# A change to a kernel

A Trainium2 kernel in raw Bass. Each change is traced through the code before it is run; then its result is given, and at the end why.

## The inputs

From the reference program:

~~~python
D_MODEL = 1024
BATCH = 1
SEQ = 256
DEPTH = 1
N_META = 16
D_MIX = D_MODEL
D_HYENA = D_MIX // 2
D_HGRN = D_MIX - D_HYENA
HYENA_ORDER = 2
SHORT_CONV = 3
FILTER_EMB = 33
FILTER_BANDS = (FILTER_EMB - 1) // 2
FILTER_HIDDEN = 64
DECAY_TARGET = 1e-2
FAST_DECAY_PCT = 0.3
SLOW_DECAY_PCT = 1.5
HGRN_HEAD_DIM = 128
HGRN_HEADS = D_HGRN // HGRN_HEAD_DIM
CHUNK = 64
N_GROUPS = 8
EXPERTS_PER_GROUP = 8
N_EXPERTS = N_GROUPS * EXPERTS_PER_GROUP
TOP_K = 2
D_EXPERT = D_MODEL // 2
MOE_BLOCK = 128
D_HYENA_PROJ = (HYENA_ORDER + 1) * D_HYENA
D_HGRN_PROJ = 5 * D_HGRN
D_IN_PROJ = D_HYENA_PROJ + D_HGRN_PROJ
EPS = 1e-6
DEPTH_2 = 2
N_MEM = 256
N_BRANCH = 5
BRANCH_WIDTH = D_MODEL // 2
N_HEADS = 4
HEAD_DIM = BRANCH_WIDTH // N_HEADS
SB_BLOCK = 128
GMLP_BLOCK = 128
GM_GROUPS = 4
CONV_WIDTH = 4
ROPE_BASE = 10000.0
_first_inputs = second_inputs
_narrow_inputs = second_inputs
_drawn_inputs = setup_inputs
def setup_inputs(seed=0):
    out = dict(first_inputs(seed))
    for name, value in second_inputs(seed + 1).items():
        if name != "x":
            out[name + "_2"] = value
    return out
def setup_inputs(seed=0):
    import zlib
    import numpy as np
    out = dict(_drawn_inputs(seed))
    spreads = {}
    factors = {'lb_bwd': 4.615,
     'b_fgate_2': 26.088,
     'hgrn_norm': 3.975,
     'filt_freq': 3.375,
     'hyena_norm': 2.772,
     'norm_ffn': 3.011}
    for name, (base, spread) in spreads.items():
        noise = np.random.default_rng([zlib.crc32(name.encode()), seed]).standard_normal(out[name].shape)
        drawn = base * np.exp(spread * noise) if base else spread * noise
        out[name] = jnp.asarray(drawn.astype(out[name].dtype))
    for name, factor in factors.items():
        out[name] = (out[name] * factor).astype(out[name].dtype)
    return out
~~~

## The kernel

This version passes the check below. Parts that the changes do not touch are left out, as marked.

~~~python
import math
from contextlib import ExitStack
import numpy as np
import concourse.bass as bass
from concourse import mybir
F32 = mybir.dt.float32
I32 = mybir.dt.int32
ALU = mybir.AluOpType
ACT = mybir.ActivationFunctionType
AX = mybir.AxisListType.X
P = 128
D = 1024
KD = D // P
SEQ = 256
META = 16
T = META + SEQ
HALF = D // 2
# ... lines 18 to 25 left out
NE, NG, EPG = 64, 8, 8
CAP = 32
GRP = 4
NGRP = NE // GRP
FE = HALF
LAYERS = 2
NH, HD = 4, 128
NC2 = SEQ // CH
NBR = 5
FG = 32
EPS = 1e-6
MAGIC = 12582912.0
TWO_PI_HI = 6.28125
TWO_PI_LO = 2 * math.pi - 6.28125
BIG = 1e30
SCALE = HD ** -0.5
WSLOT = 4096
# ... lines 43 to 48 stand in the diff
               ("ml_v",), ("ml_o",), ("ml_z",), ("rt_q", "rt_k"), ("rt_v",), ("gm_v",), ("rt_z", "gm_u"), ("gm_z",)]
ON_TOKENS = ("mem_v", "sb_v", "ml_v", "rt_v", "gm_v")
MERGE_ORDER = (4, 0, 1, 3, 2)
SHARED_W = 28300
class Pack:
    def __init__(self):
        self.parts, self.at, self.n = [], {}, 0
    def add(self, name, a):
        a = np.asarray(a, np.float32)
        full = np.zeros((P, a.shape[1]), np.float32)
        full[: a.shape[0]] = a
        self.at[name] = (self.n, a.shape[1])
        self.parts.append(full)
        self.n += a.shape[1]
    def array(self):
        return np.ascontiguousarray(np.concatenate(self.parts, axis=1))
def tiles_of(a):
# ... lines 66 to 68 left out
def shape_constants():
    c = Pack()
    i = np.arange(P)
    c.add("ident", np.eye(P))
    c.add("ones", np.ones((P, P)))
# ... lines 74 to 84 left out
    half = HD // 2
    inv = (np.float32(10000.0) ** (-(np.arange(half, dtype=np.float32) / np.float32(half)))).astype(np.float32)
# ... lines 87 to 92 left out
    c.add("slots", np.broadcast_to(np.arange(CAP)[None], (P, CAP)))
    c.add("eight", np.broadcast_to(np.arange(8)[None], (P, 8)))
    c.add("eps", np.full((P, 1), EPS))
# ... lines 96 to 99 left out
    earlier = np.zeros((P, SEQ))
# ... lines 101 to 104 left out
    for at, kt, qs in ((0, 0, np.arange(SEQ)), (SEQ, 1, np.arange(P, SEQ))):
# ... lines 106 to 132 left out
def cols(v):
    v = np.asarray(v)
    return v.reshape(-1, P).T
def first_params(a):
    c = Pack()
    c.add("norm_mix", cols(a["norm_mix"]))
    c.add("norm_ffn", cols(a["norm_ffn"]))
    c.add("norm_final", cols(a["norm_final"]))
    c.add("conv_w", cols(a["conv_w"]))
    c.add("conv_b", cols(a["conv_b"]))
    c.add("skip", cols(a["filt_skip"]))
    c.add("hyena_norm", cols(a["hyena_norm"]))
    c.add("lb", np.concatenate([cols(a["lb_fwd"]), cols(a["lb_bwd"])], axis=1))
    c.add("hgrn_norm", cols(a["hgrn_norm"]))
# ... lines 147 to 150 left out
def layer_params(a, l):
    c = Pack()
    c.add("norm_pre", cols(a["norm_pre_2"][l]))
    c.add("norm_post", cols(a["norm_post_2"][l]))
    c.add("mem_norm", cols(a["mem_norm_2"][l]))
    c.add("conv_q", cols(a["conv_q_2"][l]))
    c.add("conv_k", cols(a["conv_k_2"][l]))
# ... lines 158 to 160 left out
class Chain:
    def __init__(self, eng, sem):
        self.eng, self.sem, self.base, self.n = eng, sem, 0, 0
# ... lines 164 to 171 left out
    def end_turn(self, per):
        assert self.n == per, (self.sem, self.n)
class Layout:
    def __init__(self, arena, at=0):
        self.arena, self.at = arena, at
    def take(self, *dims):
        n = int(np.prod(dims))
        v = self.arena[:, self.at:self.at + n]
        self.at += n
        if len(dims) == 2:
            v = v.rearrange("p (a b) -> p a b", b=dims[1])
        elif len(dims) == 3:
            v = v.rearrange("p (a b c) -> p a b c", b=dims[1], c=dims[2])
        return v
def norm_squares(act, src, squares, done):
    act.activation(squares, src, ACT.Square).then_inc(done, 1)
def norm_sum(pe, ones, squares, n, out, done):
    for k in range(n):
        last = pe.matmul(out, ones, squares[:, k, :], start=(k == 0), stop=(k == n - 1))
    last.then_inc(done, 1)
def norm_rstd(act, chain, out, total, width, eps, done):
    chain.link(act.activation(out, total, ACT.Ln, bias=eps, scale=1.0 / width))
    act.activation(out, out, ACT.Exp, scale=-0.5).then_inc(done, 1)
def build_program(nc, d, spot):
    with ExitStack() as ctx:
        named = {}
        def sem(name):
            if name not in named:
                named[name] = nc.alloc_semaphore(name)
            return named[name]
        ring = ctx.enter_context(nc.sbuf_tensor("ring", [P, RING, WSLOT], F32))
        arena = ctx.enter_context(nc.sbuf_tensor("arena", [P, SHARED_W], F32))
        rounds = ctx.enter_context(nc.sbuf_tensor("rounds", [P, 2], I32))
        pos_i = ctx.enter_context(nc.sbuf_tensor("pos_i", [P, SEQ], I32))
        ps = ctx.enter_context(nc.psum_tensor("ps", [P, 8, 512], F32))
        lay = Layout(arena)
# ... lines 208 to 224 left out
        ident, ones, eps = C("ident"), C("ones"), C("eps")
        m1 = Layout(arena, free_at)
# ... lines 227 to 230 left out
        assert m1.at <= SHARED_W, m1.at
        scratch = ring[:, RING1:RING, :].rearrange("p a b -> p (a b)")
# ... lines 233 to 236 left out
        assert m2.at <= 2 * WSLOT
# ... lines 238 to 248 left out
        assert m3.at <= HG * TP
        JOB_AT, STEP_OF, JOB_ENDS, at = {}, {}, [], 0
# ... lines 251 to 257 left out
        MERGE_AT = at
        for _ in range(PAIRS // 2):
            at += 4
            JOB_ENDS.append(at)
        OUT_AT = at
        for _ in range(2):
            at += 4
            JOB_ENDS.append(at)
        JOBS = at
        NU = len(JOB_ENDS)
        assert JOBS % 2 == 0 and NU % RING2 == 0
        def job(name, i):
            return JOB_AT[name] + i * STEP_OF[name]
        ly = Layout(arena, free_at)
        w_if = ly.take(KD, FG + 4)
        y_all = ly.take(NBR, 4, SEQ)
# ... lines 274 to 279 stand in the diff
        xa_s = ly.take(8, 4)
        gm_st, gm_mv, gm_x = ly.take(2, 8), ly.take(2, 2), ly.take(2, P)
        rt_q, rt_k, rt_v = ly.take(4, SEQ), ly.take(4, SEQ), ly.take(2, HALF)
        r_mem = ly.at
        mem_t = ly.take(KD, SEQ)
        ml_qk = arena[:, r_mem:r_mem + 8 * SEQ]
# ... lines 286 to 294 stand in the diff
        gm_u, gm_v = la.take(4, SEQ), la.take(2, HALF)
        assert ly.at <= SHARED_W, (ly.at, SHARED_W)
        spare = ring[:, RING2:RING, :].rearrange("p a b -> p (a b)")
        lw = Layout(spare)
        sb_q, sb_k, sb_v = lw.take(4, SEQ), lw.take(4, SEQ), lw.take(2, HALF)
        sb_z, sb_sp, sb_w = lw.take(2, 3 * P), lw.take(3 * P), lw.take(3 * P)
        keyneg = lw.take(3 * P)
        r_three = lw.at
        lw = Layout(spare)
        wide = lw.take(8, SEQ + 4)
        wide_flat = spare[:, 0:8 * SEQ]
        ml_v = lw.take(2, HALF)
        ml_o = lw.take(4, SEQ)
        assert lw.at <= r_three
        lw = Layout(spare)
        hn_sq, hn_r = lw.take(4, SEQ), lw.take(4, SEQ)
# ... lines 311 to 319 left out
        assert lw.at <= (RING - RING2) * WSLOT
# ... lines 321 to 327 left out
        assert lw.at <= (RING - RING2) * WSLOT
# ... lines 329 to 333 left out
        def P2(l, name, i=0, rows=P, row=0):
            at, w = spot["layer"][name]
            return param2[row:row + rows, bass.ds(l * w_param2 + at + i, 1)]
# ... lines 337 to 348 left out
        def layers_sync(sp):
            with sp.Fori(0, LAYERS) as l:
                w2 = d["w_layers"]
                for u in range(NU):
                    s = u % RING2
                    before = JOB_ENDS[u - RING2] if u >= RING2 else JOB_ENDS[NU - RING2 + u] - JOBS
                    job_done(sp, l, before - 1)
                    width = 3072 if len(UNIT_AT) <= u < len(UNIT_AT) + PAIRS // 2 else WSLOT
                    sp.dma_start(ring[:, s, 0:width], w2[bass.ds(l * NU + u, 1), :, 0:width].rearrange("a p n -> (a p) n")).then_inc(sem(f"w3_in{s}"), 16)
            out = d["out"].rearrange("(k p) t -> p k t", p=P)
            for k in range(0, KD, 2):
                sp.wait_ge(sem("x_out"), LAYERS * KD + k + 2)
                sp.dma_start(out[:, k:k + 2, :], x_tok[:, k:k + 2, :]).then_inc(sem("out"), 16)
            sp.wait_ge(sem("out"), 16 * KD // 2)
        def layers_pe(pe):
            pe.sem_inc(sem("job"), JOBS)
            pe.sem_inc(sem("job_out0"), JOBS // 2)
            pe.sem_inc(sem("job_out1"), JOBS // 2)
            pe.sem_inc(sem("x_out"), KD)
            with pe.Fori(0, LAYERS) as l:
# ... lines 369 to 372 left out
                def strip(name, s, lhs=an):
# ... lines 374 to 376 left out
                    t = ring[:, u % RING2, :].rearrange("p (s k m) -> p s k m", s=4, k=KD)
# ... lines 378 to 384 left out
                def on_tokens(name, m, lhs=an):
# ... lines 386 to 388 left out
                    t = ring[:, u % RING2, :].rearrange("p (s k m) -> p s k m", s=4, k=KD)
# ... lines 390 to 394 left out
                def project(name, lhs=an):
                    for i in range(2 if name in ON_TOKENS else 4):
                        (on_tokens if name in ON_TOKENS else strip)(name, i, lhs)
                for k in range(KD):
                    w("sq_pre", KD, k + 1)
                    last = pe.matmul(ps[:, 3, 0:SEQ], ones, an[:, k, :], start=(k == 0), stop=(k == KD - 1))
# ... lines 401 to 419 left out
                for hd in range(NH):
# ... lines 421 to 426 left out
                    pe.matmul(bank[:, P:SEQ], ones, sb_sp[:, SEQ:3 * P], start=False, stop=True, skip_group_check=True).then_inc(sem("sr_ps"), 1)
# ... lines 428 to 445 left out
                for hd in range(NH):
# ... lines 447 to 452 left out
                    for st in range(2):
                        for mt in range(2):
                            last = pe.transpose(ps[:, 4 + hd % 2, mt * SEQ + st * P:mt * SEQ + (st + 1) * P],
                                                xa_l[:, hd % 2, st, mt * P:(mt + 1) * P], ident)
# ... lines 457 to 467 left out
                for k in range(KD):
                    last = pe.matmul(ps[0:FG + 4, 2, 0:SEQ], w_if[:, k, :], an[:, k, :], start=(k == 0), stop=(k == KD - 1))
# ... lines 470 to 473 left out
                for tt in range(2):
                    last = pe.matmul(ps[:, 3, 4 * tt:4 * tt + 4], ml_g[0:4, 0, tt * P:(tt + 1) * P], ident[0:4, 0:4], start=True, stop=True)
# ... lines 476 to 494 left out
                for hd in range(NH):
# ... lines 496 to 502 left out
                    causal_sum(ps[:, 4 + hd % 2, SEQ:2 * SEQ], lambda kt: ones, ml_w[:, hd % 2, :]).then_inc(sem("mo_ps"), 1)
# ... lines 504 to 515 left out
                for i, src in enumerate((rt_q, rt_q, rt_k, rt_k)):
                    pe.matmul(ps[:, 2 + i, :], C("rot"), xr(src[:, 2 * (i % 2):2 * (i % 2) + 2, :]), start=True, stop=True).then_inc(sem("rr_ps"), 1)
# ... lines 518 to 547 left out
                for p in range(PAIRS):
# ... lines 549 to 552 left out
                    t = ring[:, u % RING2, (p % 2) * 1536:(p % 2 + 1) * 1536].rearrange("p (k m) -> p k m", m=P)
                    j = MERGE_AT + 2 * p
                    evacuated(pe, l, j - 2)
                    for k in range(KD):
                        last = pe.matmul(ps[:, j % 2, 0:SEQ], t[:, k, :], an[:, k, :], start=(k == 0), stop=(k == KD - 1))
# ... lines 558 to 565 left out
                for i in range(KD + 1):
                    if i < KD:
# ... lines 568 to 570 left out
                        t = ring[:, u % RING2, :].rearrange("p (s k m) -> p s k m", s=4, k=KD)
# ... lines 572 to 578 left out
                    if i >= 1:
                        w("post_sq", KD, i)
                        last = pe.matmul(ps[:, 2, 0:SEQ], ones, post_sq[:, i - 1, :], start=(i == 1), stop=(i == KD))
                last.then_inc(sem("ss_post"), 1)
        def layers_act(act):
# ... lines 584 to 586 left out
            with act.Fori(0, LAYERS) as l:
# ... lines 588 to 591 left out
                def take(name, i, dst, scale=None):
                    j = job(name, i)
                    job_done(act, l, j)
                    src = ps[:, j % 2, :] if name in ON_TOKENS else ps[:, j % 2, 0:SEQ]
                    ins = act.mul(dst, src, scale) if scale else act.copy(dst, src)
                    ins.then_inc(sem(f"job_out{j % 2}"), 1)
# ... lines 598 to 601 left out
                for k in range(KD):
                    w("x_out", KD, k + 1)
                    act.activation(an[:, k, :], x_tok[:, k, :], ACT.Square).then_inc(sem("sq_pre"), 1)
                for dst, name in ((w_if, "w_if"), (gm_ws, "gm_ws")):
                    act.dma_start(xr(dst), d[name][bass.ds(l, 1)].rearrange("a p n -> (a p) n")).then_inc(sem("in_layer"), 16)
                act.dma_start(late, d["late"]).then_inc(sem("in_layer"), 16)
                act.dma_start(xr(gm_rows), d["gm_rows"][bass.ds(l, 1), :].rearrange("a n -> (a n)").partition_broadcast(P)).then_inc(sem("in_rows"), 16)
                w("ss_pre", 1, 1)
                norm_rstd(act, lc, rstd[:, 0:SEQ], ps[:, 3, 0:SEQ], D, eps, sem("pre_r"))
# ... lines 611 to 616 left out
                def sb_softplus(hd):
# ... lines 618 to 624 left out
                    act.activation(sb_sp, sb_sp, ACT.Ln, bias=ones[:, 0:1]).then_inc(sem("sb_ln"), 1)
# ... lines 626 to 657 left out
                link(act.activation(wide_flat, wide_flat, ACT.Ln, bias=ones[:, 0:1]))
# ... lines 659 to 662 left out
                act.activation(ml_g[0:4, 2, :], ml_g[0:4, 2, :], ACT.Ln, bias=ones[0:4, 0:1]).then_inc(sem("mg_l"), 1)
# ... lines 664 to 689 left out
                def head_rstd(tag, at):
                    w(f"{tag}_var", 1, 1)
                    link(act.activation(xr(hn_r), ps[:, at:at + 2, :].rearrange("p a b -> p (a b)"), ACT.Ln, bias=eps))
# ... lines 693 to 711 left out
                link(act.activation(gm_mv[:, :, 1], gm_mv[:, :, 1], ACT.Ln, bias=eps))
# ... lines 713 to 730 left out
                norm_rstd(act, lc, rstd[:, 0:SEQ], ps[:, 2, 0:SEQ], D, eps, sem("post_r"))
                lc.end_turn(per)
        def layers_dve(dve):
            vc = Chain(dve, sem("dve_layer_chain"))
            link, tick = vc.link, vc.tick
            link(dve.tensor_scalar(mean_of, ones, 1.0 / P, None, ALU.mult))
            start, per = vc.n, DVE_LINKS
            with dve.Fori(0, LAYERS) as l:
# ... lines 739 to 752 left out
                for k in range(KD):
                    dve.scalar_tensor_tensor(an[:, k, :], x_tok[:, k, :], P2(l, "norm_pre", k), rstd[:, 0:SEQ], ALU.mult, ALU.mult).then_inc(sem("pre_n"), 1)
                link(dve.tensor_scalar(keyneg, C("keymask"), BIG, -BIG, ALU.mult, ALU.add))
                for k in range(KD):
                    dve.scalar_tensor_tensor(mem_t[:, k, :], mem_raw[:, k, :], P2(l, "mem_norm", k), hn_mem, ALU.mult, ALU.mult).then_inc(sem("mem_n"), 1)
# ... lines 758 to 868 left out
                def head_scale(src, tag, y, done):
                    w(f"{tag}_r", 1, 1)
                    link(dve.tensor_tensor(xr(src), xr(src), xr(hn_r), ALU.mult))
                    dve.tensor_tensor(xr(y), xr(y), xr(src), ALU.mult).then_inc(sem(done), 1)
                w("ml_h", NH, NH)
                head_scale(ml_q, "mlh", y_all[:, 1], "ml_y")
                for i, src in enumerate((rt_q, rt_q, rt_k, rt_k)):
                    s = src[:, 2 * (i % 2):2 * (i % 2) + 2, :]
# ... lines 877 to 949 left out
        assert m1.at <= SHARED_W, m1.at
# ... lines 951 to 954 left out
        assert m4.at <= 3 * 4 * HALF
        m5 = Layout(ring[:, RING1 - 2:RING1, :].rearrange("p a b -> p (a b)"))
# ... lines 957 to 959 left out
        assert m5.at <= 2 * WSLOT
# ... lines 961 to 963 left out
        decay = m6.take(2, NCH)
        head_sq, hyena_sq = a[:, 0:4, :], a[:, 4:8, :]
        assert m6.at <= 2 * WSLOT
        e1 = Layout(arena, free_at)
        xn = e1.take(2, D)
        router = e1.take(KD, NG + NE)
        logits = e1.take(2, NG + NE)
        pick = e1.take(2, NE)
        slot_of = e1.take(2, NE)
        chosen = e1.take(2, NE)
        small = e1.take(24, 16)
        onehot = e1.take(2, P)
        weighted = e1.take(2, P)
        xg = e1.take(KD, P)
        back = e1.take(SEQ)
        gate_e = e1.take(FE)
# ... lines 980 to 986 stand in the diff
            return v.rearrange("p a b -> p (a b)")
        block_one = ExitStack()
        block = block_one.enter_context(nc.Block())
        def job_evacuated(eng, j):
            eng.wait_ge(sem(f"strip_out{j % 2}"), j // 2 + 1)
        def strip_at(j):
            return ps[:, j % 2, 0:T]
        @block.sync
        def _(sp):
            sp.dma_start(const, d["const"]).then_inc(sem("in_const"), 16)
            sp.dma_start(param1, d["param1"]).then_inc(sem("in_param1"), 16)
            for l in range(LAYERS):
                sp.dma_start(param2[:, l * w_param2:(l + 1) * w_param2], d["param2"][l]).then_inc(sem("in_param2"), 16)
            sp.dma_start(pos_i[:, :], d["positions"].partition_broadcast(P)).then_inc(sem("in_pos"), 16)
            sp.dma_start(feat[0:33, 0:T], d["features"][0:33, 0:T]).then_inc(sem("in_feat"), 16)
            sp.dma_start(fw1[0:33, :], d["filt_w1"]).then_inc(sem("in_feat"), 16)
            sp.dma_start(fw2[0:64, :], d["filt_w2"]).then_inc(sem("in_feat"), 16)
            sp.dma_start(xr(h), d["h"]).then_inc(sem("in_h"), 16)
            sp.dma_start(fw3[0:64, :, :], d["filt_w3"].rearrange("k (a b) -> k a b", b=HALF)).then_inc(sem("in_w3"), 16)
            sp.dma_start(xr(window), d["features"][:, T:T + 3 * HALF]).then_inc(sem("in_w3"), 16)
            sp.dma_start(four.rearrange("p a b c -> p (a b c)"), d["fourier"]).then_inc(sem("in_four"), 16)
            for u in range(10):
# ... lines 1009 to 1027 stand in the diff
            def strip(j, unit, s, rhs, n):
                if j % 4 == 0:
                    pe.wait_ge(sem(f"w1_in{unit % RING1}"), 16 * (unit // RING1 + 1))
                if j >= 2:
                    job_evacuated(pe, j - 2)
                w = ring[:, unit % RING1, :].rearrange("p (s k m) -> p s k m", s=4, k=KD)
                for k in range(KD):
                    last = pe.matmul(ps[:, j % 2, 0:n], w[:, s, k, :], rhs(k), start=(k == 0), stop=(k == KD - 1))
                last.then_inc(sem("strip"), 1)
            pe.wait_ge(sem("in_feat"), 48)
            pe.matmul(ps[0:64, 2, 0:T], fw1[0:33, :], zT[0:33, :], start=True, stop=True).then_inc(sem("hid"), 1)
            pe.wait_ge(sem("sq_mix"), 1)
            pe.wait_ge(sem("in_const"), 16)
            norm_sum(pe, ones, a, KD, ps[:, 3, 0:T], sem("ss_mix"))
            pe.wait_ge(sem("hid_act"), 1)
            pe.matmul(ps[0:64, 2, 0:T], fw2[0:64, :], hid[0:64, :], start=True, stop=True).then_inc(sem("hid"), 1)
            pe.wait_ge(sem("hid_act"), 2)
            pe.wait_ge(sem("in_w3"), 32)
            n = 0
            for tt in range(3):
                for c in range(4):
                    if n >= 4:
                        pe.wait_ge(sem("filt"), n - 3)
                    pe.matmul(ps[0:TW[tt], 4 + n % 4, :], hid[0:64, tt * P:tt * P + TW[tt]], fw3[0:64, c, :],
# ... lines 1052 to 1059 left out
            for o in range(2):
                for part, basis in ((0, cosm), (1, sinm)):
                    for ft in range(3):
# ... lines 1063 to 1066 left out
                        for tt in range(3):
                            last = pe.matmul(ps[0:TW[ft], 4 + n % 4, :], basis[0:TW[tt], tt, ft * P:ft * P + TW[ft]],
                                             filt[0:TW[tt], tt, 2 * part + o, :], start=(tt == 0), stop=(tt == 2))
# ... lines 1070 to 1073 left out
            def conv_stage(n):
                o, k = n // 8, n % 8
                if k == 0:
# ... lines 1077 to 1079 left out
                    for tt in range(3):
                        if tt == 2:
                            pe.wait_ge(sem("zt"), 3 * o + 1)
                        for c in range(4):
                            last = pe.transpose(ps[0:TW[tt], 2 + tt % 2, c * P:(c + 1) * P], conv[:, c, tt * P:tt * P + TW[tt]], ident)
                        last.then_inc(sem("zt_ps"), 1)
                elif k < 4:
# ... lines 1087 to 1090 left out
                    for part, basis in ((0, cosm), (1, sinm)):
                        for tt in range(3):
                            last = pe.matmul(ps[0:TW[ft], 4 + part, :], basis[0:TW[tt], tt, ft * P:ft * P + TW[ft]],
                                             zt[0:TW[tt], tt, :], start=(tt == 0), stop=(tt == 2))
# ... lines 1095 to 1105 left out
            for c in range(NCH):
# ... lines 1107 to 1112 left out
                for hd in range(NH):
                    last = pe.transpose(ps[0:CH, 6 + c % 2, hd * P:(hd + 1) * P], hg[:, 12 + hd, c * CH:(c + 1) * CH], ident)
# ... lines 1115 to 1117 left out
            def head_sum(hd):
                pe.wait_ge(sem("sq_head"), hd + 1)
                pe.matmul(ps[:, HEAD_BANKS[hd], 0:T], ones, head_sq[:, hd, :], start=True, stop=True).then_inc(sem("ss_head"), 1)
            job_evacuated(pe, HY + HG - 2)
            job_evacuated(pe, HY + HG - 1)
            for it in range(2 * NH):
# ... lines 1124 to 1136 left out
                for i in range(NCH - 1):
                    c = i + bwd
                    last = pe.transpose(ps[0:CH, 7, i * P:(i + 1) * P], f_kd[:, b, c * CH:(c + 1) * CH], ident)
# ... lines 1140 to 1157 left out
                    last = pe.matmul(ps[:, out, c * CH:(c + 1) * CH], vt[0:CH, c, hd * P:(hd + 1) * P],
                                     sc_m[0:CH, b, c * CH:(c + 1) * CH], start=(c == 0 and not bwd), stop=False, skip_group_check=True)
                    if c != (NCH - 1 if bwd else 0):
                        i = c if bwd else c - 1
                        last = pe.matmul(ps[:, out, c * CH:(c + 1) * CH], states[:, b, i * P:(i + 1) * P],
                                         f_qe[:, b, c * CH:(c + 1) * CH], start=False, stop=False, skip_group_check=True)
                last.then_inc(sem("scan_ps"), 1)
                if 3 * it + 5 < 16:
                    conv_stage(3 * it + 5)
                if it == 6:
                    pe.wait_ge(sem("sq_hy"), 1)
                    norm_sum(pe, ones, hyena_sq, 4, ps[:, 4, 0:T], sem("ss_hy"))
                    head_sum(0)
                    head_sum(1)
                if it == 7:
                    head_sum(2)
# ... lines 1174 to 1180 stand in the diff
            pe.sem_inc(sem("unit_free"), 2)
            norm_sum(pe, ones, a[:, :, 0:SEQ], KD, ps[:, 2, 0:SEQ], sem("ss_ffn"))
            pe.wait_ge(sem("normed_ffn"), KD)
            pe.wait_ge(sem("in_router"), 16)
            for tt in range(2):
                for k in range(KD):
                    last = pe.matmul(ps[:, 7, tt * (NG + NE):(tt + 1) * (NG + NE)], a[:, k, tt * P:(tt + 1) * P], router[:, k, :],
                                     start=(k == 0), stop=(k == KD - 1))
            last.then_inc(sem("logits_ps"), 1)
            n = 0
            for tt in range(2):
                for k in range(KD):
                    if n >= 4:
                        pe.wait_ge(sem("xn"), n - 3)
                    pe.transpose(ps[:, 3 + n % 4, 0:P], a[:, k, tt * P:(tt + 1) * P], ident).then_inc(sem("xn_ps"), 1)
                    n += 1
            pe.wait_ge(sem("chosen"), 1)
            pe.matmul(ps[:, 7, 0:NE], C("before"), chosen[:, 0, :], start=True, stop=True)
            pe.matmul(ps[:, 7, NE:2 * NE], ones, chosen[:, 0, :], start=True, stop=False)
# ... lines 1200 to 1250 stand in the diff
        def _(act):
            ac = Chain(act, sem("act_chain"))
            act.preload_act_table_set(LN_EXP)
            act.wait_ge(sem("in_h"), 16)
            norm_squares(act, xr(h), xr(a), sem("sq_mix"))
            act.wait_ge(sem("in_const"), 16)
            act.wait_ge(sem("ss_mix"), 1)
            norm_rstd(act, ac, rstd, ps[:, 3, 0:T], D, eps, sem("rstd_mix"))
            for i in range(2):
                act.wait_ge(sem("hid_arg"), i + 1)
                act.activation(hid[0:64, :], hid[0:64, :], ACT.Sin).then_inc(sem("hid_act"), 1)
            for j in range(HY + HG):
                if j == 4:
                    for n in range(12):
                        o, part, ft = n // 6, n // 3 % 2, n % 3
                        act.wait_ge(sem("spectrum_ps"), n + 1)
# ... lines 1267 to 1290 left out
            def head_rstd(hd):
                act.wait_ge(sem("ss_head"), hd + 1)
                norm_rstd(act, ac, head_sq[:, hd, :], ps[:, HEAD_BANKS[hd], 0:T], P, eps, sem("rstd_head"))
            for step in range(2 * NH + 1):
# ... lines 1295 to 1303 left out
                if step == 8:
                    act.wait_ge(sem("ss_hy"), 1)
                    norm_rstd(act, ac, rstd, ps[:, 4, 0:T], HALF, eps, sem("rstd_hy"))
# ... lines 1307 to 1319 left out
                    act.wait_ge(sem("z"), 12)
                    act.activation(hyena_sq, conv[:, 0:4, :], ACT.Square).then_inc(sem("sq_hy"), 1)
            head_squares(NH - 1)
            head_rstd(NH - 2)
            head_rstd(NH - 1)
            act.wait_ge(sem("strip_out0"), 20)
            act.wait_ge(sem("strip_out1"), 20)
            act.dma_start(xr(router), d["router"]).then_inc(sem("in_router"), 16)
            act.dma_start(xr(mem_raw), d["mem"]).then_inc(sem("in_mem"), 16)
            norm_squares(act, x_tok, an, sem("sq_ffn"))
            act.wait_ge(sem("ss_ffn"), 1)
            norm_rstd(act, ac, rstd[:, 0:SEQ], ps[:, 2, 0:SEQ], D, eps, sem("rstd_ffn"))
            for n in range(2 * KD):
                act.wait_ge(sem("xn_ps"), n + 1)
                act.copy(xn[:, n // KD, (n % KD) * P:(n % KD + 1) * P], ps[:, 3 + n % 4, 0:P]).then_inc(sem("xn"), 1)
            act.wait_ge(sem("route_arg"), 1)
# ... lines 1336 to 1342 stand in the diff
                with act.Fori(0, NGRP) as g:
# ... lines 1344 to 1357 stand in the diff
        def _(dve):
            vc = Chain(dve, sem("dve_chain"))
            link, tick = vc.link, vc.tick
            dve.memset(padded[:, :, 0:1], 0.0)
            dve.memset(padded[:, :, T + 1:T + 2], 0.0).then_inc(sem("edges"), 1)
            dve.wait_ge(sem("in_param1"), 16)
            for i in range(2):
                dve.wait_ge(sem("hid"), i + 1)
                ph, wr = hid[0:64, :], wrap[0:64, :]
                link(dve.tensor_scalar(ph, ps[0:64, 2, 0:T], P1(f"filt_b{i + 1}", rows=64), P1("filt_freq", rows=64), ALU.add, ALU.mult))
                link(dve.tensor_scalar(wr, ph, 0.5 / math.pi, MAGIC, ALU.mult, ALU.add))
                link(dve.tensor_scalar(wr, wr, -MAGIC, None, ALU.add))
                link(dve.scalar_tensor_tensor(ph, wr, -TWO_PI_HI, ph, ALU.mult, ALU.add))
                link(dve.scalar_tensor_tensor(ph, wr, -TWO_PI_LO, ph, ALU.mult, ALU.add))
                dve.tensor_scalar(ph, ph, math.pi * (1 - 1e-7), -math.pi * (1 - 1e-7), ALU.min, ALU.max).then_inc(sem("hid_arg"), 1)
                if i == 0:
# ... lines 1374 to 1379 left out
            for tt in range(3):
                for c in range(4):
                    dve.wait_ge(sem("filt_ps"), n + 1)
                    dve.tensor_tensor(filt[0:TW[tt], tt, c, :], ps[0:TW[tt], 4 + n % 4, :], window[0:TW[tt], tt, :], ALU.mult).then_inc(sem("filt"), 1)
# ... lines 1384 to 1416 left out
            for j in range(HY + HG):
                if j < HY:
                    job_evacuated(dve, j)
                    src = padded[:, j % 4, :]
                    y = conv[:, j, :]
                    link(dve.tensor_scalar(y, src[:, 0:T], P1("conv_w", j), P1("conv_b", j), ALU.mult, ALU.add))
                    link(dve.scalar_tensor_tensor(y, src[:, 1:T + 1], P1("conv_w", HY + j), y, ALU.mult, ALU.add))
                    dve.scalar_tensor_tensor(y, src[:, 2:T + 2], P1("conv_w", 2 * HY + j), y, ALU.mult, ALU.add).then_inc(sem("convolved"), 1)
# ... lines 1425 to 1438 left out
            def conv_stage(n):
                o, k = n // 8, n % 8
                if k == 0:
                    for tt in range(3):
                        dve.wait_ge(sem("zt_ps"), 3 * o + tt + 1)
                        dve.tensor_copy(zt[0:TW[tt], tt, :], ps[0:TW[tt], 2 + tt % 2, :]).then_inc(sem("zt"), 1)
# ... lines 1445 to 1548 left out
            for k in range(KD):
                dve.scalar_tensor_tensor(an[:, k, :], x_tok[:, k, :], P1("norm_ffn", k), rstd[:, 0:SEQ], ALU.mult, ALU.mult).then_inc(sem("normed_ffn"), 1)
# ... lines 1551 to 1564 left out
            dve.wait_ge(sem("logits_ps"), 1)
# ... lines 1566 to 1571 left out
            for tt in range(2):
                (link if tt else tick)(dve.tensor_reduce(e_sel[:, tt, :], pick[:, tt, :].rearrange("p (g e) -> p e g", g=NG), AX, ALU.add))
# ... lines 1574 to 1577 left out
            def spread(out, per_expert):
                for tt in range(2):
                    ins = dve.tensor_tensor(out[:, tt, :].rearrange("p (g e) -> p g e", g=NG), g_hot[:, tt, :].unsqueeze(2).to_broadcast([P, NG, EPG]),
                                            per_expert[:, tt, :].unsqueeze(1).to_broadcast([P, NG, EPG]), ALU.mult)
                    (link if tt else tick)(ins)
# ... lines 1583 to 1599 left out
            link(dve.tensor_scalar(first[:, 0, :], first[:, 0, :], 1.0 / CAP, 0.5 - 0.5 / CAP, ALU.mult, ALU.add))
# ... lines 1601 to 1603 left out
            n_rounds = dve.value_load(rounds[0:1, 0:1], min_val=1, max_val=SEQ // CAP)
            mc = Chain(dve, sem("expert_chain"))
            per = 4
            slots = C("slots").unsqueeze(1).to_broadcast([P, GRP, CAP])
            with dve.Fori(0, n_rounds) as r:
                with dve.Fori(0, NGRP) as g:
                    it = dve.snap(r * NGRP + g)
                    mc.turn(it, per, 0)
                    for tt in range(2):
                        mc.tick(dve.tensor_tensor(onehot[:, tt, :].rearrange("p (e s) -> p e s", e=GRP), slots,
                                                  slot_of[:, tt, bass.ds(g * GRP, GRP)].unsqueeze(2).to_broadcast([P, GRP, CAP]), ALU.is_equal))
                    dve.wait_ge(mc.sem, mc.base + mc.n)
                    for tt in range(2):
                        ins = dve.tensor_tensor(weighted[:, tt, :].rearrange("p (e s) -> p e s", e=GRP), onehot[:, tt, :].rearrange("p (e s) -> p e s", e=GRP),
                                                pick[:, tt, bass.ds(g * GRP, GRP)].unsqueeze(2).to_broadcast([P, GRP, CAP]), ALU.mult)
                    ins.then_inc(sem("onehot"), 1)
                    dve.wait_ge(sem("gather_ps"), it + 1)
                    for j in range(2):
                        dve.tensor_copy(xr(xg[:, 4 * j:4 * j + 4, :]), ps[:, 4 + j, :]).then_inc(sem("xg"), 1)
                    dve.wait_ge(sem("gate_exp"), it + 1)
                    mc.link(dve.tensor_scalar(gate_e, gate_e, 1.0, None, ALU.add))
# ... lines 1625 to 1633 stand in the diff
                    dve.wait_ge(sem("scatter_ps"), it + 1)
                    for k in range(0, KD, 2):
                        dve.tensor_tensor(x_tok[:, k:k + 2, :], x_tok[:, k:k + 2, :], ps[:, 4 + k // 2, :].rearrange("p (k t) -> p k t", k=2),
                                          ALU.add).then_inc(sem("scattered"), 1)
                    dve.wait_ge(sem("scattered"), it * 4 + 4)
                    mc.end_turn(per)
                dve.tensor_scalar(xr(slot_of), xr(slot_of), -float(CAP), None, ALU.add).then_inc(sem("round_end"), 1)
                dve.wait_ge(sem("round_end"), r + 1)
            dve.nop().then_inc(sem("experts_done"), 1)
            dve.wait_ge(sem("ss_final"), 1)
            dve.wait_ge(sem("rstd_final"), 1)
            for k in range(KD):
                dve.scalar_tensor_tensor(x_tok[:, k, :], x_tok[:, k, :], P1("norm_final", k), rstd[:, 0:SEQ], ALU.mult, ALU.mult).then_inc(sem("x_final"), 1)
        block_one.close()
        nc.clear_and_free_semaphores(list(named.values()))
        named.clear()
        nc.all_engine_barrier()
        with nc.Block() as block:
            @block.sync
            def _(sp):
                layers_sync(sp)
# ... lines 1655 to 1663 left out
INPUTS = ["const", "fourier", "features", "param1", "filt_w1", "filt_w2", "filt_w3", "h", "w_first", "router",
          "w_experts", "positions", "mem", "w_layers", "param2", "late", "w_if", "gm_ws", "gm_rows"]
# ... lines 1666 to 1669 left out
def units(s):
    return s.reshape(-1, 4, P, KD * P).transpose(0, 2, 1, 3).reshape(-1, P, WSLOT)
def expert_units(gate, up, down):
    out = np.empty((NGRP, 12, P, WSLOT), np.float32)
    for i, w in enumerate((gate, up)):
        out[:, 4 * i:4 * i + 4] = np.asarray(w).reshape(NGRP, GRP, 4, 2, P, FE).transpose(0, 2, 4, 3, 1, 5).reshape(NGRP, 4, P, WSLOT)
    out[:, 8:] = np.asarray(down).reshape(NGRP, GRP, 4, P, D).transpose(0, 2, 3, 1, 4).reshape(NGRP, 4, P, WSLOT)
    return out.reshape(NGRP * 12, P, WSLOT)
def layout(a):
# ... lines 1679 to 1686 left out
    router = np.concatenate([a["w_router_group"][0], a["w_router_expert"][0].reshape(D, NE)], axis=1)
    out["router"] = router.reshape(KD, P, NG + NE).transpose(1, 0, 2).reshape(P, -1)
    out["w_experts"] = expert_units(a["w_gate"][0], a["w_up"][0], a["w_down"][0])
# ... lines 1690 to 1703 left out
    for l in range(LAYERS):
# ... lines 1705 to 1714 left out
        pair = np.concatenate([gate, up], axis=3)[list(MERGE_ORDER)].transpose(1, 0, 2, 3).reshape(-1, 2, P, 1536).transpose(0, 2, 1, 3).reshape(-1, P, 3072)
        parts.append(np.concatenate([pair, np.zeros((len(pair), P, WSLOT - 3072), np.float32)], axis=2))
# ... lines 1717 to 1721 left out
    w_if = np.zeros((LAYERS, D, FG + 4), np.float32)
# ... lines 1723 to 1727 left out
def kernel(**inputs):
# ... lines 1729 to 1737 left out
    d["out"] = nc.dram_tensor("out", (D, SEQ), F32, kind="ExternalOutput").ap()
    build_program(nc, d, spot)
    r = run_bass_kernel_spmd(nc, [send], core_ids=[0])
    return r.results[0]["out"].T.reshape(1, SEQ, D)
~~~

## The check

Each version is built for the chip and then run in the instruction-level simulator with its race detector on. The run must end, and the outputs must be finite and agree with the reference within bounds. A version can fail by a data race, a semaphore race, a deadlock, NaN or inf, wrong values, a read of memory that it has not written, or a refusal by the build. The simulator fills memory that was never written with NaN and refuses most reads of bytes that still belong to an earlier tile.

## Change 1, to the kernel above

~~~diff
--- before.py
+++ after.py
@@ -43,6 +43,8 @@
 LN_EXP = "natural_log_exp_and_others"
 RING = 6
 RING1 = 4
+DEEP = 8
+DEEP_SLOTS = (2, 3, 4, 5, 6, 7, 0, 1)
 HEAD_BANKS = (2, 3, 5, 7)
 RING2 = 3
 UNIT_GROUPS = [("sb_q",), ("sb_k",), ("sb_v",), ("sb_z",), ("mem_k", "xa_q"), ("mem_v",), ("xa_z",), ("ml_q", "ml_k"),
@@ -274,6 +276,9 @@
         esig = ly.take(2, SEQ)
         gm_ws = ly.take(4, P)
         gm_rows = ly.take(3, HALF)
+        ly_mem_at = ly.at
+        mem_raw, hn_mem = ly.take(KD, SEQ), ly.take(SEQ)
+        ly_mem_end = ly.at
         mean_of = ly.take(P)
         n_lc = sum(w for _, w in spot["late"].values())
         late = ly.take(n_lc)
@@ -286,9 +291,7 @@
         la = Layout(arena, r_mem)
         ml_q, ml_k = la.take(4, SEQ), la.take(4, SEQ)
         r_two = ly.at
-        mem_sq = ly.take(KD, SEQ)
-        mem_raw = ly.take(KD, SEQ)
-        hn_mem = ly.take(SEQ)
+        ly.take(KD, SEQ)
         la = Layout(arena, r_two)
         xa_l, xa_t = la.take(2, 2, SEQ), la.take(2, 2, SEQ)
         la = Layout(arena, r_two)
@@ -980,7 +983,11 @@
         mid = e1.take(FE)
         mid_t = e1.take(FE // P, P)
         y_slot = e1.take(D)
-        assert e1.at <= SHARED_W
+        more_at = SHARED_W - (DEEP - RING) * WSLOT
+        assert e1.at <= ly_mem_at and ly_mem_end <= more_at, (e1.at, ly_mem_at, ly_mem_end, more_at)
+        def deep_slot(n):
+            q = DEEP_SLOTS[n % DEEP]
+            return ring[:, q, :] if q < RING else arena[:, more_at + (q - RING) * WSLOT:more_at + (q - RING + 1) * WSLOT]
         x_tok = h[:, :, META:T]
         an = a[:, :, 0:SEQ]
         def xr(v):
@@ -1009,19 +1016,18 @@
                 if u >= RING1:
                     sp.wait_ge(sem("strip"), 4 * (u - RING1 + 1))
                 sp.dma_start(ring[:, u % RING1, :], d["w_first"][u]).then_inc(sem(f"w1_in{u % RING1}"), 16)
-            def expert_unit(v, g, free):
-                s = (v + 2) % RING
-                sp.wait_ge(sem("unit_free"), free + v + 1)
-                src = d["w_experts"][bass.ds(g * 12 + v, 1), :, :].rearrange("a p n -> (a p) n")
-                sp.dma_start(ring[:, s, :], src).then_inc(sem(f"w2_in{s}"), 16)
-            for v in range(12):
-                expert_unit(v, 0, 0)
+            def expert_unit(n, g, free):
+                sp.wait_ge(sem("unit_free"), free + n + 1)
+                src = d["w_experts"][bass.ds(g * 24 + n, 1), :, :].rearrange("a p n -> (a p) n")
+                sp.dma_start(deep_slot(n), src).then_inc(sem(f"w2_in{n % DEEP}"), 16)
+            for n in range(24):
+                expert_unit(n, 0, 0)
             sp.wait_ge(sem("rounds"), 1)
             n_rounds = sp.value_load(rounds[0:1, 0:1], min_val=1, max_val=SEQ // CAP)
-            with sp.Fori(1, n_rounds * NGRP) as it:
-                g = sp.snap(it % NGRP)
-                for v in range(12):
-                    expert_unit(v, g, it * 12)
+            with sp.Fori(1, n_rounds * (NGRP // 2)) as it:
+                g = sp.snap(it % (NGRP // 2))
+                for n in range(24):
+                    expert_unit(n, g, it * 24)
             sp.wait_ge(sem("in_param2"), 16 * LAYERS)
         @block.tensor
         def _(pe):
@@ -1174,7 +1180,7 @@
             head_sum(NH - 1)
             pe.wait_ge(sem("mixed_hg"), NH)
             pe.wait_ge(sem("mixed_hy"), NH)
-            pe.sem_inc(sem("unit_free"), 4)
+            pe.sem_inc(sem("unit_free"), DEEP - 2)
             for j in range(HY + HG, HY + HG + KD):
                 strip(j, j // 4, j % 4, lambda k: conv[:, k, META:T] if k < 4 else hg[:, k - 4, TP - SEQ:TP], SEQ)
             pe.wait_ge(sem("sq_ffn"), 1)
@@ -1200,51 +1206,53 @@
             pe.matmul(ps[:, 7, NE:2 * NE], C("before"), chosen[:, 1, :], start=False, stop=True)
             pe.matmul(ps[:, 7, 2 * NE:3 * NE], ones, chosen[:, 0, :], start=True, stop=False)
             pe.matmul(ps[:, 7, 2 * NE:3 * NE], ones, chosen[:, 1, :], start=False, stop=True).then_inc(sem("slots_ps"), 1)
+            pe.wait_ge(sem("sq_mem"), 1)
+            norm_sum(pe, ones, an, KD, ps[:, 1, 0:SEQ], sem("ss_mem"))
             pe.wait_ge(sem("rounds"), 1)
             n_rounds = pe.value_load(rounds[0:1, 0:1], min_val=1, max_val=SEQ // CAP)
             with pe.Fori(0, n_rounds) as r:
-                with pe.Fori(0, NGRP) as g:
-                    it = pe.snap(r * NGRP + g)
-                    pe.wait_ge(sem("onehot"), it + 1)
-                    for k in range(KD):
+                with pe.Fori(0, NGRP // 2) as g:
+                    pair = pe.snap(r * (NGRP // 2) + g)
+                    for half in range(2):
+                        it = pe.snap(pair * 2 + half)
+                        pe.wait_ge(sem("onehot"), it + 1)
+                        for k in range(KD):
+                            for tt in range(2):
+                                last = pe.matmul(ps[:, 4 + k // 4, (k % 4) * P:(k % 4 + 1) * P], xn[:, tt, k * P:(k + 1) * P],
+                                                 onehot[:, tt, :], start=(tt == 0), stop=(tt == 1))
+                        last.then_inc(sem("gather_ps"), 1)
                         for tt in range(2):
-                            last = pe.matmul(ps[:, 4 + k // 4, (k % 4) * P:(k % 4 + 1) * P], xn[:, tt, k * P:(k + 1) * P],
-                                             onehot[:, tt, :], start=(tt == 0), stop=(tt == 1))
-                    last.then_inc(sem("gather_ps"), 1)
-                    for tt in range(2):
-                        last = pe.transpose(ps[:, 7, tt * P:(tt + 1) * P], weighted[:, tt, :], ident)
-                    last.then_inc(sem("back_ps"), 1)
-                    pe.wait_ge(sem("xg"), 2 * it + 2)
-                    for v in range(8):
-                        s = (v + 2) % RING
-                        pe.wait_ge(sem(f"w2_in{s}"), it * 32 + (v // RING + 1) * 16)
-                        w = ring[:, s, :].rearrange("p (k e n) -> p k e n", k=2, n=FE)
-                        for k in range(2):
-                            for e in range(GRP):
-                                last = pe.matmul(ps[CAP * e:CAP * (e + 1), v // 4, :], xg[:, (v % 4) * 2 + k, CAP * e:CAP * (e + 1)],
-                                                 w[:, k, e, :], start=(v % 4 == 0 and k == 0), stop=(v % 4 == 3 and k == 1))
-                        last.then_inc(sem("unit_free"), 1)
-                    pe.wait_ge(sem("mid"), it + 1)
-                    for c in range(FE // P):
-                        last = pe.transpose(ps[:, 6, c * P:(c + 1) * P], mid[:, c * P:(c + 1) * P], ident)
-                    last.then_inc(sem("mid_ps"), 1)
-                    pe.wait_ge(sem("mid_t"), it + 1)
-                    for v in range(8, 12):
-                        s = (v + 2) % RING
-                        pe.wait_ge(sem(f"w2_in{s}"), it * 32 + (v // RING + 1) * 16)
-                        w = ring[:, s, :].rearrange("p (e n) -> p e n", n=D)
-                        for half in range(2):
-                            for e in range(GRP):
-                                last = pe.matmul(ps[CAP * e:CAP * (e + 1), 2 + half, :], mid_t[:, v - 8, CAP * e:CAP * (e + 1)],
-                                                 w[:, e, half * 512:(half + 1) * 512], start=(v == 8), stop=(v == 11))
-                        last.then_inc(sem("unit_free"), 1)
-                    pe.wait_ge(sem("y_slot"), 2 * it + 2)
-                    for k in range(KD):
-                        last = pe.matmul(ps[:, 4 + k // 2, (k % 2) * SEQ:(k % 2 + 1) * SEQ], y_slot[:, k * P:(k + 1) * P], back,
-                                         start=True, stop=True)
-                    last.then_inc(sem("scatter_ps"), 1)
-            pe.wait_ge(sem("sq_mem"), 1)
-            norm_sum(pe, ones, mem_sq, KD, ps[:, 1, 0:SEQ], sem("ss_mem"))
+                            last = pe.transpose(ps[:, 7, tt * P:(tt + 1) * P], weighted[:, tt, :], ident)
+                        last.then_inc(sem("back_ps"), 1)
+                        pe.wait_ge(sem("xg"), 2 * it + 2)
+                        for v in range(8):
+                            n = half * 12 + v
+                            pe.wait_ge(sem(f"w2_in{n % DEEP}"), pair * 48 + (n // DEEP + 1) * 16)
+                            w = deep_slot(n).rearrange("p (k e n) -> p k e n", k=2, n=FE)
+                            for k in range(2):
+                                for e in range(GRP):
+                                    last = pe.matmul(ps[CAP * e:CAP * (e + 1), v // 4, :], xg[:, (v % 4) * 2 + k, CAP * e:CAP * (e + 1)],
+                                                     w[:, k, e, :], start=(v % 4 == 0 and k == 0), stop=(v % 4 == 3 and k == 1))
+                            last.then_inc(sem("unit_free"), 1)
+                        pe.wait_ge(sem("mid"), it + 1)
+                        for c in range(FE // P):
+                            last = pe.transpose(ps[:, 6, c * P:(c + 1) * P], mid[:, c * P:(c + 1) * P], ident)
+                        last.then_inc(sem("mid_ps"), 1)
+                        pe.wait_ge(sem("mid_t"), it + 1)
+                        for v in range(8, 12):
+                            n = half * 12 + v
+                            pe.wait_ge(sem(f"w2_in{n % DEEP}"), pair * 48 + (n // DEEP + 1) * 16)
+                            w = deep_slot(n).rearrange("p (e n) -> p e n", n=D)
+                            for cols in range(2):
+                                for e in range(GRP):
+                                    last = pe.matmul(ps[CAP * e:CAP * (e + 1), 2 + cols, :], mid_t[:, v - 8, CAP * e:CAP * (e + 1)],
+                                                     w[:, e, cols * 512:(cols + 1) * 512], start=(v == 8), stop=(v == 11))
+                            last.then_inc(sem("unit_free"), 1)
+                        pe.wait_ge(sem("y_slot"), 2 * it + 2)
+                        for k in range(KD):
+                            last = pe.matmul(ps[:, 4 + k // 2, (k % 2) * SEQ:(k % 2 + 1) * SEQ], y_slot[:, k * P:(k + 1) * P], back,
+                                             start=True, stop=True)
+                        last.then_inc(sem("scatter_ps"), 1)
             pe.wait_ge(sem("sq_final"), 1)
             norm_sum(pe, ones, an, KD, ps[:, 0, 0:SEQ], sem("ss_final"))
         @block.scalar
@@ -1336,7 +1344,10 @@
             act.activation(small[:, 4:6, 0:8], small[:, 4:6, 0:8], ACT.Exp).then_inc(sem("route_exp"), 1)
             act.activation(small[:, 14:16, 0:1], small[:, 14:16, 0:1], ACT.Exp).then_inc(sem("route_exp"), 1)
             act.wait_ge(sem("in_mem"), 16)
-            norm_squares(act, mem_raw, mem_sq, sem("sq_mem"))
+            act.wait_ge(sem("logits_ps"), 1)
+            norm_squares(act, mem_raw, an, sem("sq_mem"))
+            act.wait_ge(sem("ss_mem"), 1)
+            norm_rstd(act, ac, hn_mem, ps[:, 1, 0:SEQ], D, eps, sem("rstd_mem"))
             act.wait_ge(sem("rounds"), 1)
             n_rounds = act.value_load(rounds[0:1, 0:1], min_val=1, max_val=SEQ // CAP)
             with act.Fori(0, n_rounds) as r:
@@ -1344,14 +1355,12 @@
                     it = act.snap(r * NGRP + g)
                     act.wait_ge(sem("back_ps"), it + 1)
                     act.copy(back, ps[:, 7, 0:SEQ]).then_inc(sem("back"), 1)
-                    act.wait_ge(sem("unit_free"), it * 12 + 6 + 4)
+                    act.wait_ge(sem("unit_free"), it * 12 + DEEP + 4)
                     act.activation(gate_e, ps[:, 0, :], ACT.Exp, scale=-1.0).then_inc(sem("gate_exp"), 1)
                     act.wait_ge(sem("mid_ps"), it + 1)
                     act.copy(xr(mid_t), ps[:, 6, :]).then_inc(sem("mid_t"), 1)
             act.wait_ge(sem("experts_done"), 1)
             norm_squares(act, x_tok, an, sem("sq_final"))
-            act.wait_ge(sem("ss_mem"), 1)
-            norm_rstd(act, ac, hn_mem, ps[:, 1, 0:SEQ], D, eps, sem("rstd_mem"))
             act.wait_ge(sem("ss_final"), 1)
             norm_rstd(act, ac, rstd[:, 0:SEQ], ps[:, 0, 0:SEQ], D, eps, sem("rstd_final"))
         @block.vector
@@ -1625,9 +1634,9 @@
                     mc.link(dve.reciprocal(gate_e, gate_e))
                     dve.tensor_tensor(gate_e, ps[:, 0, :], gate_e, ALU.mult).then_inc(sem("gated"), 1)
                     dve.wait_ge(sem("gated"), it + 1)
-                    dve.wait_ge(sem("unit_free"), it * 12 + 6 + 8)
+                    dve.wait_ge(sem("unit_free"), it * 12 + DEEP + 8)
                     dve.tensor_tensor(mid, gate_e, ps[:, 1, :], ALU.mult).then_inc(sem("mid"), 1)
-                    dve.wait_ge(sem("unit_free"), it * 12 + 6 + 12)
+                    dve.wait_ge(sem("unit_free"), it * 12 + DEEP + 12)
                     for half in range(2):
                         dve.tensor_copy(y_slot[:, half * 512:(half + 1) * 512], ps[:, 2 + half, :]).then_inc(sem("y_slot"), 1)
                     dve.wait_ge(sem("back"), it + 1)
~~~

### Trace

1. The diff, in order.
   - Constants `DEEP = 8` and `DEEP_SLOTS`.
   - `mem_raw` and `hn_mem` move up in layout `ly`, between `ly_mem_at` and `ly_mem_end`. `mem_sq` goes, and a nameless `ly.take(KD, SEQ)` stands in its place.
   - `more_at`, an assert and `deep_slot`: two more weight slots at the top of `arena`.
   - Sync: `expert_unit` counts n = 0..23 over a pair of groups, with semaphores `w2_in0..7`.
   - PE: `unit_free` gains `DEEP - 2`. The memory norm's sum moves ahead of the expert loop and reads `an` into bank 1. The loop runs over pairs and halves.
   - ACT: the squares of `mem_raw` go to `an`, and `norm_rstd` for `hn_mem` moves ahead of the loop, reading bank 1. The `unit_free` threshold uses `DEEP`.
   - DVE: two thresholds use `DEEP`.

2. Slots. `n % 8` = 0..3 gives ring 2, 3, 4, 5; 4 and 5 give arena slots 6 and 7; 6 and 7 give ring 0 and 1. `more_at` = 28300 - 2*4096 = 20108, so slot 6 is 20108..24203 and slot 7 is 24204..28299, inside the arena. Ring 0 and 1 last hold `w_first` units 8 and 9 (8 % 4 = 0, 9 % 4 = 1). Those are freed by `pe.sem_inc(sem("unit_free"), 2)`, which stands after the last strips and the wait on `sq_ffn`. ACT issues that square after `strip_out0` and `strip_out1` reach 20, so n = 6 (needs 7) cannot start before the strips are evacuated. This closes.

3. Credits and arrivals. Before the loop `unit_free` totals 6 + 2 = 8. Unit n waits for `free + n + 1`: n = 0 needs 1, n = 7 needs 8, n = 8 needs 9, which is the first `then_inc` of the loop, on the unit in the same slot. Pair 1 has `free` = 24, so its n = 0 needs 25 = 8 + 17: seventeen units consumed, the last being n = 16, which is in the same slot. Each slot is filled three times per pair, 48 in all. For n = 23 PE waits for `pair * 48 + 48` on `w2_in7`; for n = 0 of pair 1 it waits for 64 on `w2_in0`. Only one fill of a slot is in flight at a time, because the next waits for consumption. The counts close.

4. Thresholds. ACT waits `it * 12 + DEEP + 4`: at it = 0 that is 12, four gate units consumed. DVE waits 16 and 20, eight and twelve units. At the last group of one round, it = 15, they are 192, 196 and 200; PE's total is 8 + 16*12 = 200. The sync queue runs `n_rounds * 8` trips counting the peeled one, 24 units each, the same total of 192 per round. No hang here.

5. Do the arena slots overwrite live data? Units 4 and 5 may land once `unit_free` is 6, after `mixed_hg` and `mixed_hy`, while strips 32 to 39 still read `conv` and `hg`. Whether those two reach past column 20108 rests on lines 208 to 236, which are left out. The printed assert compares only `e1`, `ly_mem` and `more_at`. This stays undecided.

6. `mem_raw` is loaded by ACT's queue after both `strip_out` waits, and the assert `e1.at <= ly_mem_at and ly_mem_end <= more_at` keeps it off the router buffers and the weight slots. `wait_ge(sem("in_mem"), 16)` precedes the square. Closed as far as printed.

7. Is `an` free when the squares overwrite it? Its readers are the logit matmuls and the sixteen transposes. ACT waits for `xn_ps` up to 16 in its copy loop and the diff adds `act.wait_ge(sem("logits_ps"), 1)`. The later overwrite by `sq_final` follows ACT's own wait on `ss_mem`, after which PE has finished reading. Closed by those waits.

8. PSUM bank 1. PE's write `norm_sum(pe, ones, an, KD, ps[:, 1, 0:SEQ], sem("ss_mem"))` follows `sq_mem`, which ACT signals after all strip evacuations, so the earlier users of bank 1 are done. ACT then waits for `ss_mem` and reads `ps[:, 1, 0:SEQ]` with Ln in `norm_rstd`. Who holds back the next write of bank 1?

9. That write is the expert matmul at v = 4 of the first trip: `ps[CAP * e:CAP * (e + 1), v // 4, :]` with v // 4 = 1, columns 0 to 511, over all 128 partitions. It covers every byte that Ln reads. PE's waits between `norm_sum` and it are `rounds` 1, `onehot` 1, `xg` 2 and `w2_in0..4` 16. The last group comes from the sync queue's first fills, which need only credits 1 to 5. `onehot` and `xg` come from DVE, whose printed waits before them in the expert loop are its own chain and `gather_ps`.

10. Could `rounds`, or the left-out DVE lines leading to it, wait for ACT's Ln? The semaphore that reports that norm is `rstd_mem`. In the passing version it was raised only after `experts_done`, so a wait on it before the loop would have hung there; no unchanged line has one. ACT itself waits for `rounds` after the norm, and the later ACT signals `back`, `gate_exp` and `mid_t` all follow the Ln. Does any of them reach PE before v = 4? DVE waits for `gate_exp` only after it has raised `xg`, and for `back` only after `y_slot`; PE waits for `mid` after v = 7. None reaches it. In the passing version the norm stood after the loop and no later expert write followed it.

11. So at it = 0, ACT's read of bank 1 and PE's write at v = 4 are unordered. The gather and its DVE copies lie between in time, but they are no dependence. The Trainium skill's page on PSUM says engines run under semaphores alone, with a TensorE write and a ScalarE read of one bank and quadrant at once a collision, and advises guarding by bank. The race detector would see an unordered pair whatever the timing.

12. Rest, briefly. `cols` as a loop variable is local to the PE function, so the helper `cols` is untouched. Bank 0 for `ss_final` and `rstd` comes after `experts_done`. `hn_mem` is written before the loop and lies off `e1`, so it survives.

13. Weighing: slot counts, credits and thresholds agree; the place of `conv` and `hg` is undecided and could also be a race. The bank 1 pair is present on every schedule at the first trip of the expert loop. The forecast is a data race between ACT's Ln on `ps[:, 1, 0:SEQ]` and the first up-projection matmul into bank 1.

Verdict before the run: it fails with a data race (chance of passing: 7 in 100).

### Result

The version failed with a data race.

~~~text
PsumBankConflict: PSUM bank conflict (core 0): PE WRITE(ps) and the earlier Activation READ(ps) both use PSUM bank 1, partitions 0-31, and nothing orders them: the earlier instruction is Activation instruction #152 and engine PE is only synchronized with Activation instructions through #151.
Prior Instruction I-1981 : ACT Activation wait:S[ss_mem]>=1 out=[dt.float32@arena_set+17673:[[28300, 128], [1, 256]]] in=[dt.float32@ps_set+512:[[4096, 128], [1, 256]], dt.float32@arena_set+2281:[[28300, 128], [1, 1]], 0.0009765625, 0] func=ActivationFunctionType.Ln  update:S[act_chain]++1
Current Instruction I-1434 :  PE Matmult wait:S[w2_in4]>=R[PE_tmp_1395] out=[dt.float32@ps_set+512:[[4096, 32], [1, 512]]] in=[dt.float32@arena_set+20108:[[28300, 128], [1, 512]], dt.float32@arena_set+11705:[[28300, 128], [1, 32]]] start_tensor_calc=True stop_tensor_calc=False tile_size=(128, 32) tile_position=(0, 0) 
~~~

## Trying a fix

Steps 8 to 11 found this. Activation #152 is the Ln of `hn_mem` after `ss_mem`; the PE matmul after `w2_in4` is v = 4, writing bank 1. The moved `norm_sum` and `norm_rstd` set it off. PE needs a wait on `rstd_mem` before the expert loop.

~~~diff
--- before.py
+++ after.py
@@ -1209,4 +1209,5 @@
             pe.wait_ge(sem("sq_mem"), 1)
             norm_sum(pe, ones, an, KD, ps[:, 1, 0:SEQ], sem("ss_mem"))
+            pe.wait_ge(sem("rstd_mem"), 1)
             pe.wait_ge(sem("rounds"), 1)
             n_rounds = pe.value_load(rounds[0:1, 0:1], min_val=1, max_val=SEQ // CAP)
~~~

`rstd_mem` rises with the Exp that follows the linked Ln on ACT, so PE's wait orders the bank 1 read before every expert write. ACT needs only `ss_mem`, already issued by PE, so no cycle arises, and the one increment gives the count 1. No space is added. What remains is a hidden fault: the second arena slot against left-out live tiles, or later trips of the loop. The counts of steps 3 and 4 speak against the latter. Chance of passing: 87 in 100.

The patched version passed the check.

The run confirms that one wait on `rstd_mem` orders the first expert write to bank 1 after ACT's read; the patched version was not run on a chip. The patch cures the fault and keeps the whole change. It also holds PE's first gather, its first transposes of `weighted` and the units v = 0 to 3 behind ACT's Ln and Exp, although only v = 4 needs the order, and needs it only against the Ln.

## Why change 1 failed

The deciding rule is in the Trainium skill's page on PSUM: guard a bank by semaphore. Before the change the norm followed the expert loop, so no expert write to bank 1 came after its read.

On a chip, an overlap of the two would raise `PSUM_COLLISION` and spoil the read, by the PSUM page. Whether the gather's delay always keeps them apart is not run.

The trace in hindsight. Steps 9 to 11 decided it. The counts in steps 2 to 4 recompute: 20108 for the first arena slot, 25 = 8 + 17, 48 semaphore counts per slot and pair (three fills of 16), and 192, 196 and 200 at it = 15.

One false attribution, in step 11: "page on PSUM says engines run under semaphores alone". That statement is on the architecture overview page; the PSUM page gives the collision and the guard rule.

Step 5 rested on left-out lines. Its doubt over `conv` and `hg` is answered for the simulator, since the patched version keeps the same arena slots. Step 10 inferred the left-out DVE waits, and the message's "only synchronized with Activation instructions through #151" settles it.

To carry over. When a read of PSUM is moved ahead of other work, find the next access by another engine to the same bank and quadrant, and name the wait, or the chain of waits, that makes it follow that read. The signal that fed the read does not order what comes after it.
